# Hybrid RG-LRU and short-convolution layer with top-4 mixture of experts

A Trainium2 kernel in raw Bass, and a series of changes to it. Each change is traced through the code, then its result is given.

The input projection runs as 56 weight pieces through rings of four slots: the sync queue loads `raw`, ScalarE's `split_high` stores the rounded part in `w_hi`, and VectorE's `split_low` stores the remainder in `w_lo`. TensorE multiplies each piece with the equally split `x_hi` and `x_lo` as three products into one PSUM bank, and ScalarE takes the bank with bias and activation. VectorE walks eight column blocks `c` of seven pieces each, doing the convolutions and the gated recurrence and calling `ahead(j)` to split pieces in advance. The counting semaphores `raw_in`, `hi_ok`, `lo_ok`, `proj_done` and `proj_taken` order the four queues, and the counts follow the pieces: `raw_in` rises by 16 a load, and `proj_taken` starts with eight counts for the `x_hi` copies. Later stages project out, normalise, route tokens to four of 32 experts and stream expert weights through a ring of eleven slots.

## The inputs

The reference program's inputs, by name, type and shape:

~~~text
x_prompt: float32 [1, 256, 1024]
x_sample: float32 [8, 8, 1024]
state_rglru_h: float32 [1, 8, 1024]
state_rglru_conv: float32 [1, 8, 3, 1024]
state_shortconv: float32 [1, 8, 2, 1024]
w_in: float32 [1, 1024, 7168]
b_in: float32 [1, 7168]
conv_a_w: float32 [1, 4, 1024]
conv_a_b: float32 [1, 1024]
lru_wa: float32 [1, 16, 64, 64]
lru_ba: float32 [1, 1024]
lru_wx: float32 [1, 16, 64, 64]
lru_bx: float32 [1, 1024]
lru_lambda: float32 [1, 1024]
conv_b_w: float32 [1, 3, 1024]
w_out: float32 [1, 1024, 1024]
ln1_g: float32 [1, 1024]
ln1_b: float32 [1, 1024]
router_w: float32 [1, 1024, 32]
router_b: float32 [1, 32]
w_gu: float32 [1, 32, 1024, 2048]
b_gu: float32 [1, 32, 2048]
w_down: float32 [1, 32, 1024, 1024]
b_down: float32 [1, 32, 1024]
ln2_g: float32 [1, 1024]
ln2_b: float32 [1, 1024]
~~~

## The kernel

This version passes the check below. Parts that the changes do not touch are left out, as marked.

~~~python
from contextlib import ExitStack
import concourse.bass as bass
from concourse import mybir
P = 128
D = 1024
KC = D // P
SEQ, DB, DS = 256, 8, 8
NS = DB * DS
T = SEQ + NS
TILES = [(0, P), (P, P), (2 * P, NS)]
IN_W = 7 * D
NP = 7 * KC
RING = 4
SLOTS, UNITS = 11, 6
HALVED = (0, 1, 2, 4, 10)
SLOT_OF = (2, 0, 1, 4, 3, 5, 6, 7, 8, 9, 10)
FREED, SPLIT = SLOTS, SLOTS + 4
WIDE = 4 * D
LOOP = 14
ALONE = (0, LOOP, LOOP + 2)
AHEAD, FIRST_X = 3, 3
NE, TOPK, FF = 32, 4, 1024
ROWS = 64
MAX_EXTRA = T * TOPK // ROWS
NB = (T + ROWS - 1) // ROWS
HALF = 512
ALPHA = 2.0 ** 0.25
EPS = 1e-5
LIMIT, SW_ALPHA = 7.0, 1.702
XA, GA, BG, CG, V, MA, MB = range(7)
ORDER = [XA, CG, V, GA, BG, MA, MB]
CAW, CAB, LBA, LBX, LAM, CBW, BIN = 0, 32, 40, 48, 56, 64, 88
NPRM = BIN + 7 * KC
ALU = mybir.AluOpType
ACT = mybir.ActivationFunctionType
AX_X = mybir.AxisListType.X
F32 = mybir.dt.float32
F32R = mybir.dt.float32r
I32 = mybir.dt.int32
U32 = mybir.dt.uint32
ds = bass.ds
XB, TB, CB = 2, 3, (4, 6, 4)
NEXT_LAST = ((1, 6), (0, 4), (2, 2))
LAST_SUMS = ((1, 6), (0, 4), (2, 0))
T_ORDER = (2, 0, 1)
XT_BANK = {2: 5, 0: 0, 1: 2}
LG_BANK = {2: 4, 0: 5, 1: 0}
PREV, LIST = LOOP - 1, 24
LOWEST, HIGHEST = -3.0e38, 3.0e38
class Chain:
    def __init__(self, eng, sem):
        self.eng, self.sem, self.n, self.off = eng, sem, 0, 0
    def __call__(self, ins):
        ins.then_inc(self.sem, 1)
        self.n += 1
        self.eng.wait_ge(self.sem, self.off + self.n)
def hybrid_layer(nc, x_prompt, x_sample, state_h, state_conv, state_sc, w_in, b_in, conv_a_w,
                 conv_a_b, lru_wa, lru_ba, lru_wx, lru_bx, lru_lambda, conv_b_w, w_out, ln1_g,
                 ln1_b, router_w, router_b, w_gu, b_gu, w_down, b_down, ln2_g, ln2_b,
                 y_prompt, y_sample, h_prompt, conv_prompt, sc_prompt, h_sample, conv_sample,
                 sc_sample):
    ctx = ExitStack()
    with ctx:
        def sb(name, shape, dt=F32):
            return ctx.enter_context(nc.sbuf_tensor(name, shape, dt))
        def sem(name):
            return ctx.enter_context(nc.semaphore(name))
        base = -(-nc.sbuf_base // 32) * 32
        size = (nc.sbuf_usable_end - base) // 32 * 32
        ctx.enter_context(nc.sbuf_tensor("arena", [P, size // 4], F32))
        slot = 4 * WIDE
        XT, X1 = SLOTS * slot, SLOTS * slot + 12 * D
        MID = X1 + 12 * D
        MID_SIZE = 10 * D
        at = [MID + MID_SIZE]
        def place(name, shape, offset, dt=F32):
            return nc.alloc_sbuf_tensor_at(name, shape, dt, offset=base + offset)
        def small_tile(name, shape, dt=F32):
            n = 4
            for d in shape[1:]:
                n *= d
            at[0] += -(-n // 32) * 32
            assert at[0] <= size, at[0] - size
            return place(name, shape, at[0] - -(-n // 32) * 32, dt)
        ring = place("ring", [P, 2 * SLOTS, WIDE // 2], 0)
        raw = place("raw", [P, RING, KC, P], 8 * slot)
        w_hi = place("w_hi", [P, RING, KC, P], 9 * slot, F32R)
        w_lo = place("w_lo", [P, RING, KC, P], 4 * slot, F32R)
        dsm = place("dsm", [P, 2 * D], 7 * slot + 8 * D)
        bias_raw = place("bias_raw", [P, 3 * HALF], 2 * slot)[:, :]
        dat = [0]
        def in_dsm(n):
            dat[0] += n
            assert dat[0] <= 2 * D
            return dsm[:, dat[0] - n:dat[0]]
# ... lines 96 to 108 left out
        st_rows = x1[:, 2, :]
        x_hi = place("x_hi", [P, KC, T], 6 * slot, F32R)
        x_lo = place("x_lo", [P, KC, T], 6 * slot + 10 * D, F32R)
        ln_b = place("ln_b", [P, D], 7 * slot)[:, :]
        ln_g = place("ln_g", [P, D], 7 * slot + 4 * D)[:, :]
# ... lines 114 to 140 left out
        PS = ctx.enter_context(nc.psum_tensor("PS", [P, 8, HALF], F32))
# ... lines 142 to 148 left out
        def halves(ap):
            return ap.rearrange("p (a n) -> p a n", a=2)
        def pr(t):
            return t[:, 0:SEQ]
        def sm(t):
            return t[:, SEQ:T].rearrange("p (b s) -> p b s", b=DB)
# ... lines 155 to 157 left out
        def y_rows(a, low):
            first = ROWS * (a ^ low)
            return ys[first:first + ROWS, a, :]
# ... lines 161 to 169 left out
        def route(n):
            rat[0] += n
            assert rat[0] <= D
            return x_tok[:, 2, rat[0] - n:rat[0]]
# ... lines 174 to 186 left out
        x_in = [sem(f"x_in{t}") for t in range(3)]
        prm_in, st_in, wab_in, misc_in, ln_in = (sem(n) for n in
                                                 ("prm_in", "st_in", "wab_in", "misc_in", "ln_in"))
        raw_in = [sem(f"raw_in{j}") for j in range(RING)]
        hi_ok, lo_ok = sem("hi_ok"), sem("lo_ok")
        wout_in = [sem(f"wout_in{j}") for j in range(4)]
        bias_in, bias_hi, bias_ok = sem("bias_in"), sem("bias_hi"), sem("bias_ok")
        ln2_in = sem("ln2_in")
        last_in = [sem(f"last_in{h}") for h in range(4)]
        unit_in = [sem(f"unit_in{s}") for s in range(SLOTS)]
        freed_in, split_in = sem("freed_in"), sem("split_in")
        const_ok, zero_ok, pool_own = sem("const_ok"), sem("zero_ok"), sem("pool_own")
        x_turned, prm_turned, st_turned = sem("x_turned"), sem("prm_turned"), sem("st_turned")
        proj_done, proj_taken = sem("proj_done"), sem("proj_taken")
        gates_done, gates_taken = sem("gates_done"), sem("gates_taken")
        wcur_ok = sem("wcur_ok")
        prm_ok = sem("prm_ok")
        xa_free, cv_free, xc_ok, block_ok = sem("xa_free"), sem("cv_free"), sem("xc_ok"), sem("block_ok")
        t_ok, sq_ok = sem("t_ok"), sem("sq_ok")
        xlo_ok = sem("xlo_ok")
        wout_done, shifted = sem("wout_done"), sem("shifted")
        mixhi_ok, mixlo_ok, outhi_ok, outlo_ok = (sem(n) for n in ("mixhi_ok", "mixlo_ok", "outhi_ok", "outlo_ok"))
        first_read, first_free = sem("first_read"), sem("first_free")
        so_turned, so_ok = sem("so_turned"), sem("so_ok")
        var_ok, std_ok, x1_ok = sem("var_ok"), sem("std_ok"), sem("x1_ok")
        x1_turned, x1T_ok, lg_done, lg_taken = (sem(n) for n in ("x1_turned", "x1T_ok", "lg_done", "lg_taken"))
        top_ok, exp_ok = sem("top_ok"), sem("exp_ok")
        mask_ok, rank_done, gate_ok = sem("mask_ok"), sem("rank_done"), sem("gate_ok")
        consts_r, cnt_done, pad_ok = sem("consts_r"), sem("cnt_done"), sem("pad_ok")
        pos_ok, pos_turned, posT_ok = sem("pos_ok"), sem("pos_turned"), sem("posT_ok")
        tab_ok, tab_done, items_ok = sem("tab_ok"), sem("tab_done"), sem("items_ok")
        oh_ok = sem("oh_ok")
        xg_done, xg_ok, tx_done, xgT_ok = (sem(n) for n in ("xg_done", "xg_ok", "tx_done", "xgT_ok"))
        spread_done, ohT_ok = sem("spread_done"), sem("ohT_ok")
        used = sem("used")
        gm_ok, th_ok, h_ok, ht_done, hT_ok, yhi_ok, ylo_ok = (
            sem(n) for n in ("gm_ok", "th_ok", "h_ok", "ht_done", "hT_ok", "yhi_ok", "ylo_ok"))
        c_done, c_taken = sem("c_done"), sem("c_taken")
        out_ok, out_sem, so_out = sem("out_ok"), sem("out_sem"), sem("so_out")
        sum_ok, mean_ok, square_ok, spread2_ok, root_ok = (
            sem(n) for n in ("sum_ok", "mean_ok", "square_ok", "spread2_ok", "root_ok"))
        dve_own, dve_end = sem("dve_own"), sem("dve_end")
        block = ctx.enter_context(nc.Block())
        win_v = w_in[0].rearrange("(k p) n -> p k n", p=P)
        wout_v = w_out[0].rearrange("(k p) n -> p k n", p=P)
        def out_rows(j):
            return ring[:, (4, 7, 16, 17)[j], :].rearrange("p (k n) -> p k n", k=2)
        HALF_K = KC // 2
        out_hi = place("out_hi", [P, HALF_K, D], 4 * slot, F32R)
        out_lo2 = [place(f"out_lo{j}", [P, 2, D], (2 * slot, 3 * slot + slot // 2)[j], F32R) for j in range(2)]
        def out_lo(k):
            return out_lo2[k // 2][:, k % 2, :]
        def half_of(n, h):
            if n == 0:
                return ring[:, 5 + h, :]
            if n == 4 and h == 0:
                return x_tok[:, 0:2, :].rearrange("p a n -> p (a n)")
            return ring[:, 2 * SLOT_OF[n % SLOTS] + h, :]
        def rows_at(n):
            return [half_of(n, k // 2)[:, k % 2 * D:(k % 2 + 1) * D] for k in range(4)]
        mix_s = place("mix_s", [P, 2, 2, HALF_K, P], X1, F32R)
        def mix_of(t):
            return mixT[:, 0:HALF_K, t * P:(t + 1) * P]
# ... lines 250 to 252 left out
        def placed(n):
            e, u = n // UNITS, n % UNITS
            if e < NE - 2:
                return e, u
            n -= UNITS * (NE - 2)
            return (NE - 2 + n // 4, n % 4) if n < 8 else (NE - 2 + (n - 8) // 2, 4 + n % 2)
        def landed(n, it):
            twice = 2 if (n - UNITS * LOOP) % SLOTS < 2 * UNITS - SLOTS else 1
            return it * (16 * twice) + 16 * (n // SLOTS + 1 + (n % SLOTS in HALVED))
        def rows_in(i):
            return i + 1 if i < LOOP + 2 else i + 2
        @block.sync
        def _(sp):
            def load_piece(q):
                if q >= RING:
                    sp.wait_ge(lo_ok, q - RING + 1)
                col = ORDER[q % 7] * D + (q // 7) * P
                sp.dma_start(raw[:, q % RING], win_v[:, :, col:col + P]).then_inc(raw_in[q % RING], 16)
            def rows_of_unit(n, e):
                first, u = placed(n)
                e = ds(first if e is None else e, 1)
                if u < 4:
                    return 2, w_gu[0, e, 2 * u * P:2 * (u + 1) * P, :].rearrange("a (p j) n -> p (a j) n", j=2)
                u -= 4
                return 4, w_down[0, e, 4 * u * P:4 * (u + 1) * P, :].rearrange("a (p j) n -> p (a j) n", j=4)
            def load_unit(n, e=None):
                k, src = rows_of_unit(n, e)
                h = 2 * SLOT_OF[n % SLOTS]
                sp.dma_start(ring[:, h:h + 2, :].rearrange("p h (j n) -> p (h j) n", j=k // 2), src)\
                  .then_inc(unit_in[n % SLOTS], 16)
            def load_half(n, j):
                k, src = rows_of_unit(n, None)
                k //= 2
                return sp.dma_start(half_of(n, j).rearrange("p (j n) -> p j n", j=k), src[:, j * k:(j + 1) * k, :])
# ... lines 287 to 291 left out
            for src, n in ((conv_a_w, 32), (conv_a_b, 8), (lru_ba, 8), (lru_bx, 8), (lru_lambda, 8), (conv_b_w, 24)):
                v = src[0] if n > 8 else src
                sp.dma_start(vrows[rows:rows + n, 0, :], v.rearrange("a (c p) -> (a c) p", p=P)).then_inc(prm_in, 16)
                rows += n
# ... lines 296 to 301 left out
            sp.wait_ge(zero_ok, 1)
            for a, w in enumerate((lru_wa, lru_wx)):
                for j in range(2):
                    sp.dma_start(wab[64 * j:64 * j + 64, a, :, 64 * j:64 * j + 64],
# ... lines 306 to 315 left out
            def load_out(j):
                sp.dma_start(out_rows(j), wout_v[:, 2 * j:2 * j + 2, :]).then_inc(wout_in[j], 16)
# ... lines 318 to 332 left out
            for j in range(2, 4):
                sp.wait_ge(lo_ok, NP - 6 + 2 * j)
                load_out(j)
            sp.wait_ge(proj_done, NP)
            sp.dma_start(ln_b, ln1_b[0:1, :].to_broadcast([P, D])).then_inc(ln_in, 16)
            load_unit(6)
# ... lines 339 to 352 left out
            for n in range(SLOTS, UNITS * (LOOP + 2)):
# ... lines 354 to 357 left out
                elif n == SPLIT:
                    load_half(n, 1).then_inc(unit_in[4], 16)
                else:
                    load_unit(n)
            sp.wait_ge(items_ok, 1)
            n_loop = sp.value_load(pairs[0:1, 0:1], min_val=1, max_val=1 + MAX_EXTRA // 2)
            n_more = sp.value_load(pairs[0:1, 1:2], min_val=0, max_val=MAX_EXTRA // 2)
            with sp.If(n_loop > 1):
                with sp.Fori(1, n_loop) as it:
                    for s in range(2):
                        e = sp.value_load(items[0:1, 0, ds(2 * it + (s + 1), 1)], min_val=0, max_val=NE - 1)
                        for u in range(UNITS):
                            j = UNITS * s + u
                            before = (j - SLOTS if j >= SLOTS else
                                      j - 2 * UNITS if j >= 2 * UNITS - SLOTS else j + SLOTS - 2 * UNITS)
                            sp.wait_ge(used, it * (2 * UNITS) + (UNITS * LOOP + before + 1))
                            load_unit(UNITS * LOOP + j, e)
# ... lines 375 to 383 left out
            sp.dma_start(ln2b, ln2_b[0:1, :].to_broadcast([P, D])).then_inc(ln2_in, 16)
            for q, (t, _) in enumerate(LAST_SUMS):
                t0, n = TILES[t]
                sp.wait_ge(out_ok, q + 1)
                dst = y_prompt[0, t0:t0 + n, :] if t < 2 else y_sample.rearrange("b s d -> (b s) d")
                sp.dma_start(dst, x1[0:n, t, :]).then_inc(out_sem, 16)
            sp.wait_ge(out_sem, 48)
# ... lines 391 to 407 left out
        def _(act):
            def split_high(q):
                act.wait_ge(raw_in[q % RING], 16 * (q // RING + 1))
                if q >= RING:
                    act.wait_ge(proj_done, q - RING + 1)
                act.activation(w_hi[:, q % RING], raw[:, q % RING], ACT.Copy).then_inc(hi_ok, 1)
            act.dma_start(x_tok[0:NS, 2, :], x_sample.rearrange("b s d -> (b s) d")).then_inc(x_in[2], 16)
            for k in range(KC):
                if k == FIRST_X:
                    split_high(0)
                act.wait_ge(x_turned, k + 1)
                act.activation(x_hi[:, k, :], PS[:, k, 0:T], ACT.Copy).then_inc(proj_taken, 1)
            for q in range(1, AHEAD):
                split_high(q)
            act.wait_ge(prm_turned, 1)
            act.activation(prm, PS[:, 6, 0:NPRM], ACT.Copy).then_inc(gates_taken, 1)
            act.wait_ge(st_turned, 1)
            act.activation(stT, PS[:, 7, 0:KC * 48].rearrange("p (k r) -> p k r", k=KC), ACT.Copy)\
               .then_inc(gates_taken, 1)
            split_high(AHEAD)
            act.wait_ge(prm_ok, 1)
            act.activation(spt[:, 0, :], spt[:, 1, :], ACT.Exp, scale=-1.0).then_inc(prm_ok, 1)
            for q in range(NP):
                c, j = q // 7, q % 7
                m = ORDER[j]
                bias = prm[:, BIN + m * KC + c:BIN + m * KC + c + 1]
                if 0 < q < NP - AHEAD:
                    split_high(q + AHEAD)
                if q == 5:
                    act.wait_ge(prm_ok, 3)
                if q == 8:
                    act.wait_ge(bias_in, 128)
                    act.activation(bias4[:, :, :].rearrange("p b n -> p (b n)"), bias_raw, ACT.Copy)\
                       .then_inc(bias_hi, 1)
                act.wait_ge(proj_done, q + 1)
                ps = PS[:, j % 6, 0:T]
                if m == XA:
                    act.wait_ge(xa_free, c + 1)
                    act.activation(xa_p[:, 3:259], pr(ps), ACT.Identity, bias=bias)
                    act.activation(xa_s[:, :, 3:11], sm(ps), ACT.Identity, bias=bias).then_inc(proj_taken, 1)
                elif m in (CG, V, BG):
                    if m == CG:
                        act.wait_ge(block_ok, c + 1)
                    act.activation({CG: cgt, V: vt, BG: bgt}[m], ps, ACT.Identity, bias=bias).then_inc(proj_taken, 1)
                elif m == GA:
                    act.activation(gel, ps, ACT.Gelu_apprx_tanh, bias=bias).then_inc(proj_taken, 1)
                else:
                    dst, o = (tma, c) if m == MA else (tmb, KC + c)
                    act.activation(dst, ps, ACT.Tanh, bias=bhalf[:, o:o + 1], scale=0.5).then_inc(proj_taken, 1)
                if j == 6:
                    act.wait_ge(gates_done, 2 * c + 2)
                    act.activation(ti, PS[:, 7, 0:T], ACT.Tanh, bias=ghalf[:, KC + c:KC + c + 1], scale=0.5)\
                       .then_inc(gates_taken, 1)
                    act.activation(tr, PS[:, 6, 0:T], ACT.Tanh, bias=ghalf[:, c:c + 1], scale=0.5)\
                       .then_inc(gates_taken, 1)
                    act.wait_ge(gates_taken, 2 * c + 4)
                    act.activation(tr, tr, ACT.Tanh, bias=sp2[:, c:c + 1], scale=sp2[:, c:c + 1]).then_inc(t_ok, 1)
                    act.wait_ge(t_ok, c + 1)
                    act.activation(sq, tr, ACT.Sqrt).then_inc(sq_ok, 1)
            def turned(q):
                t0, n = TILES[T_ORDER[q]]
                act.wait_ge(x1_turned, q + 1)
                b = XT_BANK[T_ORDER[q]]
                if n == P:
                    src = PS[:, b:b + 2, :].rearrange("p a (k m) -> p (a k) m", m=P)
                else:
                    src = PS[:, b, :].rearrange("p (k m) -> p k m", m=n)
                act.activation(xT[:, :, t0:t0 + n], src, ACT.Copy).then_inc(x1T_ok, 1)
            act.wait_ge(wcur_ok, KC)
            act.wait_ge(block_ok, HALF_K + 1)
            for t in range(2):
                act.activation(mix_s[:, t, 0], mix_of(t), ACT.Copy).then_inc(mixhi_ok, 1)
            act.wait_ge(proj_done, NP)
            for k in range(HALF_K):
                act.wait_ge(wout_in[k // 2], 16)
                act.activation(out_hi[:, k, :], out_rows(k // 2)[:, k % 2, :], ACT.Copy).then_inc(outhi_ok, 1)
            act.wait_ge(wout_done, 1)
            act.activation(x1[0:NS, 2, HALF:D], PS[64:64 + NS, 4, :], ACT.Copy).then_inc(shifted, 1)
            for q, t in enumerate(T_ORDER):
                n = TILES[t][1]
                act.wait_ge(var_ok, q + 1)
# ... lines 489 to 503 left out
            def take_xg(count):
                act.wait_ge(xg_done, count)
                act.activation(xg_sb, PS[:, XB, :], ACT.Copy).then_inc(xg_ok, 1)
            def take_xgT(count):
                act.wait_ge(tx_done, count)
                act.activation(xgT_f, PS[:, TB, :], ACT.Copy).then_inc(xgT_ok, 1)
# ... lines 510 to 555 left out
            for missing, bank in ((2, XB), (0, 1)):
                act.wait_ge(used, 2 * UNITS * n_more + (UNITS * NE - missing))
                for a in range(2):
                    act.activation(y_rows(a, 0), PS[64 * a:64 * a + 64, bank, :], ACT.Copy).then_inc(yhi_ok, 1)
            for q, (t, _) in enumerate(LAST_SUMS):
                n = TILES[t][1]
                act.wait_ge(sum_ok, q + 1)
# ... lines 563 to 570 left out
        def _(pe):
            mm = pe.matmul
            def keep_warm(n, bank):
                for _ in range(n):
                    mm(PS[:, bank, :], ones_r[:, :], bias4[:, 0, :], start=True, stop=True)
            def keep_busy(n, bank):
                for _ in range(n):
                    mm(PS[:, bank, 0:P], ones[:, :], ones[:, :], start=True, stop=True)
            pe.wait_ge(const_ok, 1)
            keep_busy(12, 7)
            pe.wait_ge(const_ok, 5)
            def turn_tokens(t, k):
                t0, n = TILES[t]
                return pe.transpose(PS[:, k, t0:t0 + n], x_tok[0:n, t, k * P:(k + 1) * P], ident[0:n, 0:n])
            pe.wait_ge(x_in[0], 16)
            for k in range(KC):
                turn_tokens(0, k)
            pe.wait_ge(x_in[2], 16)
            pe.wait_ge(x_in[1], 16)
            for k in range(KC):
                turn_tokens(2, k)
                turn_tokens(1, k).then_inc(x_turned, 1)
            def turn_rows():
                pe.wait_ge(prm_in, 112)
                pe.transpose(PS[:, 6, 0:BIN], vrows[0:BIN, 0, :], ident[0:BIN, 0:BIN])
                pe.transpose(PS[:, 6, BIN:NPRM], vrows[0:7 * KC, 1, :], ident[0:7 * KC, 0:7 * KC])\
                  .then_inc(prm_turned, 1)
                pe.wait_ge(st_in, 48)
                for k in range(KC):
                    last = pe.transpose(PS[:, 7, k * 48:(k + 1) * 48], st_rows[0:48, k * P:(k + 1) * P],
                                        ident[0:48, 0:48])
                last.then_inc(st_turned, 1)
            for q in range(NP):
                c, j = q // 7, q % 7
                pe.wait_ge(lo_ok, q + 1)
                if q > 0:
                    pe.wait_ge(proj_taken, 7 * c + {0: 8, 6: 9}.get(j, j + 2))
                for k in range(KC):
                    if q == 0:
                        pe.wait_ge(xlo_ok, k + 1)
                    for n, (w, x) in enumerate(((w_hi, x_hi), (w_hi, x_lo), (w_lo, x_hi))):
                        last = mm(PS[:, j % 6, 0:T], w[:, q % RING, k, :], x[:, k, :],
                                  start=(k == 0 and n == 0), stop=(k == KC - 1 and n == 2))
                last.then_inc(proj_done, 1)
                if q == 0:
                    turn_rows()
                if j == 6:
                    pe.wait_ge(wcur_ok, c + 1)
                    pe.wait_ge(xc_ok, c + 1)
                    pe.wait_ge(gates_taken, 2 * c + 2)
                    for a in range(2):
                        mm(PS[:, 6 + a, 0:T], wcur[:, a, :], xc, start=True, stop=True).then_inc(gates_done, 1)
            pe.wait_ge(proj_taken, KC + 7 * KC)
            def project(t, a, ks):
                t0, n = TILES[t]
                out = PS[64 * a:64 * a + n, 4, :] if t == 2 else PS[0:n, 2 * t + a, :]
                first, final = {2: (0, KC - 1), 0: (HALF_K, -1), 1: (-1, KC - 1)}[t]
                for k in ks:
                    last = mm(out, mixT[:, k, t0:t0 + n], out_rows(k // 2)[:, k % 2, a * HALF:(a + 1) * HALF],
                              start=(k == first), stop=(k == final))
                return last
            def project_split(t, a):
                cols = slice(a * HALF, (a + 1) * HALF)
                for k in range(HALF_K):
                    pe.wait_ge(outlo_ok, k + 1)
                    for n, (x, w) in enumerate(((0, out_hi[:, k, :]), (1, out_hi[:, k, :]), (0, out_lo(k)))):
                        last = mm(PS[:, 2 * t + a, :], mix_s[:, t, x, k, :], w[:, cols],
                                  start=(t == 1 and k == 0 and n == 0), stop=(t == 0 and k == HALF_K - 1 and n == 2))
                return last
            for k in range(KC - 1):
# ... lines 641 to 662 left out
            def turn_x1(q, half=None):
                n = TILES[T_ORDER[q]][1]
                pe.wait_ge(x1_ok, q + 1 + (half or 0))
                for k in range(KC) if half is None else range(4 * half, 4 * half + 4):
                    b = XT_BANK[T_ORDER[q]] + (k * n) // HALF
                    o = (k * n) % HALF
                    last = pe.transpose(PS[:, b, o:o + n], x1[0:n, T_ORDER[q], k * P:(k + 1) * P], ident[0:n, 0:n])
                last.then_inc(x1_turned, 1)
            def logits(q):
                t = T_ORDER[q]
                t0, n = TILES[t]
                out = PS[0:n, LG_BANK[t], t * NE:(t + 2) * NE]
                mm(out, ones[0:1, 0:n], rb[0:1, :], start=True, stop=False)
                pe.wait_ge(x1T_ok, q + 1)
                for k in range(KC):
                    if q == 2 and k == KC // 2:
                        pe.wait_ge(x1T_ok, q + 2)
                    blocks = min(2, KC - k)
                    last = mm(out[:, 0:blocks * NE], xT[:, k, t0:t0 + n],
                              rw[:, k:k + blocks, :].rearrange("p a e -> p (a e)"), start=False, stop=(k == KC - 1))
                return last
# ... lines 684 to 699 left out
            pe.wait_ge(mask_ok, 1)
            mm(PS[:, 5, 0:3 * NE], upper_r[:, :], mask[:, :, :].rearrange("p t e -> p (t e)"), start=True, stop=False)
            mm(PS[:, 5, NE:3 * NE], ones_r[:, :], mask[:, 0:2, :].rearrange("p t e -> p (t e)"),
               start=False, stop=False)
            mm(PS[:, 5, 2 * NE:3 * NE], ones_r[:, :], mask[:, 0, :], start=False, stop=True).then_inc(rank_done, 1)
            for t in range(3):
                last = mm(PS[:, 4, 3 * NE:4 * NE], ones_r[:, :], mask[:, t, :], start=(t == 0), stop=(t == 2))
            last.then_inc(cnt_done, 1)
            keep_warm(3, 1)
            pe.wait_ge(so_ok, 1)
            def gather(count):
                pe.wait_ge(oh_ok, count)
                for t, (t0, n) in enumerate(TILES):
                    for a in range(2):
                        last = mm(PS[64 * a:64 * a + 64, XB, :], onehot[0:n, t, :],
                                  x1[0:n, t, a * HALF:(a + 1) * HALF], start=(t == 0), stop=(t == 2))
                last.then_inc(xg_done, 1)
            def turn_x(src, done):
                for v in range(2):
                    for j in range(2):
                        last = pe.transpose(PS[:, TB, (2 * v + j) * P:(2 * v + j + 1) * P],
                                            src[:, 2 * P * v + j:2 * P * (v + 1):2], ident[:, :])
                last.then_inc(done, 1)
            def turn_h(src, done):
                for j in range(4):
                    last = pe.transpose(PS[:, TB, j * P:(j + 1) * P], src[:, j:HALF:4], ident[:, :])
                last.then_inc(done, 1)
            def combine(t, par, bank):
                t0, n = TILES[t]
                for a in range(2):
                    last = mm(PS[0:n, bank + a, :], onehotT[:, par, t0:t0 + n], ys[:, a, :], start=True, stop=True)
                last.then_inc(c_done, 1)
            gather(1)
            def turn_tables():
                pe.wait_ge(pos_ok, 1)
                for t, (t0, n) in enumerate(TILES):
                    last = pe.transpose(PS[:, 6, t0:t0 + n], pos4[0:n, t], ident[0:n, 0:n])
                last.then_inc(pos_turned, 1)
                pe.wait_ge(tab_ok, 1)
                for a in range(2):
                    last = mm(PS[0:1, 5, 128 + a * NE:128 + (a + 1) * NE], tabc[:, a:a + 1], ident[:, 0:NE],
                              start=True, stop=True)
                last.then_inc(tab_done, 1)
            def unit(n, it):
                pe.wait_ge(unit_in[n % SLOTS], landed(n, it))
                if n == FREED:
                    pe.wait_ge(freed_in, 16)
                if n == SPLIT:
                    pe.wait_ge(split_in, 16)
                return rows_at(n)
            def chosen(par):
                return esel4[:, par].rearrange("p a r -> p (a r)")
            def add_bias(par):
                for b in range(2):
                    mm(PS[:, b, :], chosen(par), bias4[:, b, :], start=True, stop=False)
            def add_down_bias(par, bank):
                mm(PS[:, bank, :], chosen(par), bias4[:, 2, :], start=True, stop=False)
            def one_expert(i, it):
                s, n = i % 2, UNITS * i
                def sum_up(t):
                    combine(t, 1 - s, CB[t])
# ... lines 761 to 778 left out
                if i == 0:
                    pe.wait_ge(posT_ok, 1)
                mm(PS[:, TB, 0:T], chosen(s), posT4[:, :], start=True, stop=True).then_inc(spread_done, 1)
                if i > 0:
                    pe.wait_ge(ylo_ok, 2 * it + i)
# ... lines 784 to 827 left out
            def gate_up(n):
                for u in range(4):
                    w = unit(n + u, n_more)
                    for j in range(2):
                        for b in range(2):
                            for a in range(2):
                                last = mm(PS[64 * a:64 * a + 64, b, :], xgT[:, 2 * (u % 2) + j, u // 2, :],
                                          w[2 * j + b][:, a * HALF:(a + 1) * HALF],
                                          start=False, stop=(u == 3 and j == 1))
                    last.then_inc(used, 1)
            def spread(s):
                mm(PS[:, TB, 0:T], chosen(s), posT4[:, :], start=True, stop=True).then_inc(spread_done, 1)
            def down(w, h, u, rows, bank):
                for j in rows:
                    for a in range(2):
                        last = mm(PS[64 * a:64 * a + 64, bank, :], h[:, j, u, :],
                                  w[j][:, a * HALF:(a + 1) * HALF], start=False, stop=(u == 1 and j == 3))
                return last
# ... lines 846 to 875 left out
            for u in range(2):
                w = rows_at(n + 10 + u)
                for half in range(2):
                    pe.wait_ge(last_in[2 * u + half], 16)
                    last = down(w, hT_last, u, (2 * half, 2 * half + 1), 1)
                    if u == 0 and half == 1:
                        pe.wait_ge(ylo_ok, twice + i)
                        pe.wait_ge(c_taken, 6 * n_more + 3 * i)
                        for t, bank in NEXT_LAST:
                            combine(t, 0, bank)
                last.then_inc(used, 1)
            for q, (t, bank) in enumerate(LAST_SUMS):
                pe.wait_ge(c_taken, 6 * n_more + (3 * i + q + 1))
            for a in range(2):
                pe.wait_ge(ylo_ok, 2 * n_more + (NE + a))
                for t, bank in LAST_SUMS:
                    t0, n = TILES[t]
                    last = mm(PS[0:n, bank + a, :], onehotT[:, 1, t0:t0 + n], ys[:, a, :], start=True, stop=True)
                    if a == 1:
                        last.then_inc(c_done, 1)
        @block.vector
        def _(dve):
# ... lines 898 to 900 left out
            def split_low(q):
                dve.wait_ge(hi_ok, q + 1)
                dve.tensor_tensor(w_lo[:, q % RING], raw[:, q % RING], w_hi[:, q % RING].bitcast(F32),
                                  ALU.subtract).then_inc(lo_ok, 1)
            dve.wait_ge(const_ok, 3)
            dve.tensor_copy(upper_r[:, :], upper[:, :])
            dve.tensor_copy(ones_r[:, :], ones[:, :]).then_inc(consts_r, 1)
            for k in range(KC):
                if k == FIRST_X:
                    split_low(0)
                dve.wait_ge(proj_taken, k + 1)
                dve.tensor_tensor(x_lo[:, k, :], PS[:, k, 0:T], x_hi[:, k, :].bitcast(F32), ALU.subtract)\
                   .then_inc(xlo_ok, 1)
            for q in range(1, AHEAD):
                split_low(q)
            dve.wait_ge(gates_taken, 1)
# ... lines 917 to 922 left out
            link(dve.tensor_scalar(sp2, q, 0.0, None, ALU.max))
            split_low(AHEAD)
            dve.wait_ge(prm_ok, 2)
            link(dve.tensor_scalar(s1, ez, 2.0, None, ALU.add))
# ... lines 927 to 937 left out
            def par(col, c):
                return prm[:, ds(c + col, 1)]
            def stt(out, in0, scalar, in1, op0, op1):
                return dve.scalar_tensor_tensor(out=out, in0=in0, scalar=scalar, in1=in1, op0=op0, op1=op1)
            def bias_low(c, a):
                if c == 1:
                    dve.wait_ge(bias_hi, 1)
                rows = slice(64 * a + 32, 64 * a + 64)
                part = bias4[rows, c - 1, :]
                return dve.tensor_tensor(part, bias_raw[rows, (c - 1) * HALF:c * HALF], part.bitcast(F32), ALU.subtract)
            dve.wait_ge(wab_in, 64)
            for c in range(KC):
                def ahead(j):
                    if 7 * c + j < NP:
                        split_low(7 * c + j)
                def taken(j):
                    dve.wait_ge(proj_taken, c * 7 + (KC + j))
                def state(lo, n):
                    return stT[:, ds(c, 1), lo:lo + n].rearrange("p a r -> p (a r)")
                def rows_of(lo, n):
                    return so[:, ds(c, 1), lo:lo + n].rearrange("p a r -> p (a r)")
                def by_seq(ap, j):
                    return ap.rearrange("p (b j) -> p b j", j=j)
                dve.tensor_copy(wcur[:, :, :], wab[:, :, ds(c, 1), :].rearrange("p a c n -> p (a c) n"))\
                   .then_inc(wcur_ok, 1)
                link(dve.tensor_copy(xa_s[:, :, 0:3], by_seq(state(8, 24), 3)))
                ahead(4)
                taken(1)
                dve.tensor_scalar(pr(xc), xa_p[:, 0:SEQ], par(CAW, c), par(CAB, c), ALU.mult, ALU.add)
                link(dve.tensor_scalar(sm(xc), xa_s[:, :, 0:DS], par(CAW, c), par(CAB, c), ALU.mult, ALU.add))
                for j in range(1, 4):
                    stt(pr(xc), xa_p[:, j:j + SEQ], par(CAW + 8 * j, c), pr(xc), ALU.mult, ALU.add)
                    last = stt(sm(xc), xa_s[:, :, j:j + DS], par(CAW + 8 * j, c), sm(xc), ALU.mult, ALU.add)
                    if j < 3:
                        link(last)
                last.then_inc(xc_ok, 1)
                dve.tensor_copy(rows_of(9, 3), xa_p[:, SEQ:SEQ + 3])
                dve.tensor_copy(by_seq(rows_of(12, 24), 3), xa_s[:, :, DS:DS + 3]).then_inc(xa_free, 1)
                dve.tensor_copy(cv_s[:, :, 0:2], by_seq(state(32, 16), 2))
                ahead(5)
                taken(3)
                dve.tensor_tensor(cv_p[:, 2:2 + SEQ], pr(cgt), pr(vt), ALU.mult)
                link(dve.tensor_tensor(cv_s[:, :, 2:2 + DS], sm(cgt), sm(vt), ALU.mult))
                dve.tensor_scalar(pr(uc), cv_p[:, 0:SEQ], par(CBW, c), None, ALU.mult)
                link(dve.tensor_scalar(sm(uc), cv_s[:, :, 0:DS], par(CBW, c), None, ALU.mult))
                for j in range(1, 3):
                    stt(pr(uc), cv_p[:, j:j + SEQ], par(CBW + 8 * j, c), pr(uc), ALU.mult, ALU.add)
                    link(stt(sm(uc), cv_s[:, :, j:j + DS], par(CBW + 8 * j, c), sm(uc), ALU.mult, ALU.add))
                dve.tensor_copy(rows_of(36, 2), cv_p[:, SEQ:SEQ + 2])
                link(dve.tensor_copy(by_seq(rows_of(38, 16), 2), cv_s[:, :, DS:DS + 2]))
                for j in range(6, 10):
                    ahead(j)
                if 1 <= c <= 3:
                    bias_low(c, 0)
                taken(7)
                link(stt(tmb, tmb, 1.0, bgt, ALU.add, ALU.mult))
                link(dve.tensor_tensor(tmb, tmb, uc, ALU.mult))
                link(stt(tma, tma, 1.0, gel, ALU.add, ALU.mult))
                dve.wait_ge(t_ok, c + 1)
                dve.wait_ge(xc_ok, c + 1)
                stt(ti, ti, 1.0, xc, ALU.add, ALU.mult)
                link(dve.tensor_scalar(aa, tr, 1.0, None, ALU.add))
                if 1 <= c <= 3:
                    last = bias_low(c, 1)
                    if c == 3:
                        last.then_inc(bias_ok, 1)
                ahead(10)
                link(dve.reciprocal(rr, aa))
                dve.wait_ge(sq_ok, c + 1)
                dve.tensor_scalar(aa, rr, 2.0, -1.0, ALU.mult, ALU.add)
                link(dve.tensor_tensor(sq, sq, rr, ALU.mult))
                link(dve.tensor_tensor(ti, ti, sq, ALU.mult))
# ... lines 1010 to 1018 left out
            def statistics(t, n, src, h):
                link(dve.bn_stats(stat[0:n, t, h, :], src[:, h, :]))
            def normalise(t, n, src, count, g, b):
                link(dve.bn_aggr(mv[0:n, t, 0:2], stat[0:n, t, :, :]))
                dve.tensor_scalar(mv[0:n, t, 2:3], mv[0:n, t, 1:2], (4 if count < 3 else 1) * EPS, None, ALU.add)\
                   .then_inc(var_ok, 1)
                dve.wait_ge(var_ok, count + 1)
# ... lines 1026 to 1061 left out
            dve.wait_ge(ln_in, 32)
            for q, t in enumerate(T_ORDER):
                n = TILES[t][1]
                if q == 2:
                    constants()
                for h in range(2):
                    dve.wait_ge(wout_done, {2: 1, 0: 3, 1: 4 + h}[t])
                    cols = slice(h * HALF, (h + 1) * HALF)
                    if t == 2 and h == 1:
                        dve.wait_ge(shifted, 1)
                        mixed = x1[0:n, t, cols]
                    else:
                        mixed = PS[0:n, 2 * t + h, :]
                    link(stt(x1[0:n, t, cols], x_tok[0:n, t, cols], 2 * ALPHA, mixed, ALU.mult, ALU.add))
                    statistics(t, n, halves(x1[0:n, t, :]), h)
                normalise(t, n, halves(x1[0:n, t, :]), q, ln_g, ln_b).then_inc(x1_ok, 1)
            dve.wait_ge(x1_ok, 4)
            for q, t in enumerate(T_ORDER):
                n = TILES[t][1]
                dve.wait_ge(lg_done, q + 1)
# ... lines 1082 to 1091 left out
            def choose(par, e):
                return dve.tensor_copy(esel4[:, par], where4[:, :, ds(e, 1)].to_broadcast([P, 2, ROWS]))
# ... lines 1094 to 1098 left out
            def pick(par, e, b=None):
                for t in range(3):
                    if b is None:
                        last = dve.tensor_scalar(onehot[:, t, :], iota, posm[:, t, e:e + 1], None, ALU.is_equal)
                    else:
                        last = dve.tensor_scalar(onehot[:, t, :], iota, shift[:, ds(b, 1)], posm[:, t, ds(e, 1)],
                                                 ALU.add, ALU.is_equal)
                if par is not None:
                    last = choose(par, e)
                last.then_inc(oh_ok, 1)
# ... lines 1109 to 1139 left out
            def add(t, e, count, bank):
                n = TILES[t][1]
                dve.wait_ge(c_done, count - 3)
                return stt(halves(y_acc[0:n, t, :]), PS[0:n, bank:bank + 2, :], gate[0:n, t, ds(e, 1)],
                           halves(y_acc[0:n, t, :]), ALU.mult, ALU.add)
            def listed(i):
                return dve.value_load(items[0:1, 0, ds(i, 1)], min_val=0, max_val=NE - 1)
            def part(i):
                return dve.value_load(items[0:1, 1, ds(i, 1)], min_val=0, max_val=NB)
            def begin(t):
                n = TILES[t][1]
                return dve.tensor_scalar(y_acc[0:n, t, :], x1[0:n, t, :], ALPHA, None, ALU.mult)
            def low_part(count, bank=XB, halfway=False):
                for a in range(2):
                    dve.wait_ge(yhi_ok, count * 2 + (a - 1))
                    last = dve.tensor_tensor(y_rows(a, 1), PS[64 * a:64 * a + 64, bank, :], y_rows(a, 0).bitcast(F32),
                                             ALU.subtract)
                    if a == 1 or halfway:
                        last.then_inc(ylo_ok, 1)
# ... lines 1159 to 1201 left out
            def activate(s, units, count, h):
                dve.wait_ge(used, 2 * UNITS * n_more + units)
                dve.tensor_scalar(gm, gm, LIMIT, None, ALU.min).then_inc(gm_ok, 1)
                link(dve.tensor_scalar(up, up, LIMIT, -LIMIT, ALU.min, ALU.max))
                dve.wait_ge(spread_done, count)
                dve.tensor_scalar(onehotT[:, s, :], PS[:, TB, 0:T], row_at[:, 0:1], None, ALU.is_equal)\
                   .then_inc(ohT_ok, 1)
                dve.wait_ge(th_ok, count)
                link(stt(h, h, 1.0, gm, ALU.add, ALU.mult))
                stt(h, up, 1.0, h, ALU.add, ALU.mult).then_inc(h_ok, 1)
# ... lines 1212 to 1249 left out
_INS = ["x_prompt", "x_sample", "state_rglru_h", "state_rglru_conv", "state_shortconv", "w_in", "b_in", "conv_a_w",
        "conv_a_b", "lru_wa", "lru_ba", "lru_wx", "lru_bx", "lru_lambda", "conv_b_w", "w_out", "ln1_g", "ln1_b",
        "router_w", "router_b", "w_gu", "b_gu", "w_down", "b_down", "ln2_g", "ln2_b"]
_OUTS = [(1, SEQ, D), (DB, DS, D), (1, 1, D), (1, 1, 3, D), (1, 1, 2, D), (1, DB, D), (1, DB, 3, D), (1, DB, 2, D)]
def kernel(**inputs):
# ... lines 1255 to 1260 left out
    for name in _INS:
        a = _np.ascontiguousarray(inputs[name])
        arrays[f"in_{name}"] = a
        args.append(nc.dram_tensor(f"in_{name}", a.shape, _mybir.dt.from_np(a.dtype), kind="ExternalInput").ap())
    for i, shape in enumerate(_OUTS):
        args.append(nc.dram_tensor(f"out_{i}", shape, _mybir.dt.float32, kind="ExternalOutput").ap())
# ... lines 1267 to 1270 left out
~~~

## The check

Each version is built for the chip and then run in the instruction-level simulator with its race detector on. The run must end, and the outputs must be finite and agree with the reference within bounds. A version can fail by a data race (a PSUM bank conflict among them), a semaphore race, a deadlock, NaN or inf, wrong values, a read of memory that it has not written, or a refusal by the build. The simulator fills memory that was never written with NaN and refuses most reads of bytes that still belong to an earlier tile.

## Change 1, to the kernel above

~~~diff
--- before.py
+++ after.py
@@ -431,7 +431,7 @@
                 c, j = q // 7, q % 7
                 m = ORDER[j]
                 bias = prm[:, BIN + m * KC + c:BIN + m * KC + c + 1]
-                if 0 < q < NP - AHEAD:
+                if 0 < q < NP - AHEAD and q != 6:
                     split_high(q + AHEAD)
                 if q == 5:
                     act.wait_ge(prm_ok, 3)
@@ -464,6 +464,8 @@
                     act.activation(tr, tr, ACT.Tanh, bias=sp2[:, c:c + 1], scale=sp2[:, c:c + 1]).then_inc(t_ok, 1)
                     act.wait_ge(t_ok, c + 1)
                     act.activation(sq, tr, ACT.Sqrt).then_inc(sq_ok, 1)
+                if q == 6:
+                    split_high(q + AHEAD)
             def turned(q):
                 t0, n = TILES[T_ORDER[q]]
                 act.wait_ge(x1_turned, q + 1)
@@ -602,15 +604,25 @@
                 last.then_inc(st_turned, 1)
             for q in range(NP):
                 c, j = q // 7, q % 7
-                pe.wait_ge(lo_ok, q + 1)
+                pe.wait_ge(hi_ok if q == 0 else lo_ok, q + 1)
                 if q > 0:
                     pe.wait_ge(proj_taken, 7 * c + {0: 8, 6: 9}.get(j, j + 2))
-                for k in range(KC):
-                    if q == 0:
-                        pe.wait_ge(xlo_ok, k + 1)
-                    for n, (w, x) in enumerate(((w_hi, x_hi), (w_hi, x_lo), (w_lo, x_hi))):
-                        last = mm(PS[:, j % 6, 0:T], w[:, q % RING, k, :], x[:, k, :],
-                                  start=(k == 0 and n == 0), stop=(k == KC - 1 and n == 2))
+                parts = (w_hi, x_hi), (w_hi, x_lo), (w_lo, x_hi)
+                if q == 0:
+                    pe.wait_ge(xlo_ok, 1)
+                    for n, (w, x) in enumerate(parts):
+                        if n == 2:
+                            pe.wait_ge(lo_ok, 1)
+                        for k in range(KC):
+                            if n < 2:
+                                pe.wait_ge((proj_taken, xlo_ok)[n], k + 1)
+                            last = mm(PS[:, 0, 0:T], w[:, 0, k, :], x[:, k, :], start=(k == 0 and n == 0),
+                                      stop=(k == KC - 1 and n == 2))
+                else:
+                    for k in range(KC):
+                        for n, (w, x) in enumerate(parts):
+                            last = mm(PS[:, j % 6, 0:T], w[:, q % RING, k, :], x[:, k, :],
+                                      start=(k == 0 and n == 0), stop=(k == KC - 1 and n == 2))
                 last.then_inc(proj_done, 1)
                 if q == 0:
                     turn_rows()
~~~

The change moves `split_high(9)` on the scalar queue to the end of the `q == 6` step, and runs piece 0's matmuls as three passes over `k` with separate waits. Two things are to be checked: whether `hi_ok` can reach 10 without a step that itself waits behind `split_low(9)`, and whether each pass of piece 0 waits for the `w_hi`, `x_hi`, `x_lo` and `w_lo` it reads.

`split_low(9)` waits for `hi_ok` 10, now raised by the last instruction of scalar step 6. Ahead of it that step waits for `proj_done` 7, `gates_done` 2 and its own `gates_taken` and `t_ok`. Piece 6's matmuls need `lo_ok` 7, from `split_low(6)`; the gate matmuls need `wcur_ok` 1 and `xc_ok` 1. VectorE raises all three before `ahead(9)`. `split_high(9)` itself needs `proj_done` 6 and the load that waits for `lo_ok` 6. No wait in the step stands behind `split_low(9)`, and `split_high(10)` still follows in step 7.

In piece 0, `hi_ok` 1 covers `w_hi` slot 0. `xlo_ok` 1 means both readers of bank 0 are done, since that subtraction itself waits for `proj_taken` 1. Pass 0 waits for `proj_taken` k + 1, raised by the copy into `x_hi[:, k, :]`. Pass 1 waits for `xlo_ok` k + 1, and pass 2 for `lo_ok` 1. The single `start` comes first, so all 24 products accumulate. Pass 1 ends at `xlo_ok` 8, which frees banks 6 and 7 for `turn_rows()`.

Verdict: it passes the check.

Result: the version passed the check.

## Change 2, on top of change 1

~~~diff
--- before.py
+++ after.py
@@ -987,6 +987,7 @@
                 dve.tensor_copy(by_seq(rows_of(12, 24), 3), xa_s[:, :, DS:DS + 3]).then_inc(xa_free, 1)
                 dve.tensor_copy(cv_s[:, :, 0:2], by_seq(state(32, 16), 2))
                 ahead(5)
+                ahead(6)
                 taken(3)
                 dve.tensor_tensor(cv_p[:, 2:2 + SEQ], pr(cgt), pr(vt), ALU.mult)
                 link(dve.tensor_tensor(cv_s[:, :, 2:2 + DS], sm(cgt), sm(vt), ALU.mult))
@@ -997,7 +998,7 @@
                     link(stt(sm(uc), cv_s[:, :, j:j + DS], par(CBW + 8 * j, c), sm(uc), ALU.mult, ALU.add))
                 dve.tensor_copy(rows_of(36, 2), cv_p[:, SEQ:SEQ + 2])
                 link(dve.tensor_copy(by_seq(rows_of(38, 16), 2), cv_s[:, :, DS:DS + 2]))
-                for j in range(6, 10):
+                for j in range(7, 10):
                     ahead(j)
                 if 1 <= c <= 3:
                     bias_low(c, 0)
~~~

The change moves the vector engine's `ahead(6)` in each column block from the later loop to directly after `ahead(5)`, before `taken(3)`. Two things are to be checked: whether `hi_ok` can reach `7 * c + 7` before the vector engine does any work after that point, and whether the `w_lo` slot of piece `7 * c + 6` has been fully read when the earlier `split_low` writes it.

`split_low(7 * c + 6)` waits for `hi_ok` 7c + 7, raised by the `split_high` at the head of scalar step 7c + 3; the largest such step, 52, is below `NP - AHEAD`. To get there ScalarE finishes steps 7c to 7c + 2, which the next vector wait, `taken(3)`, demands as well with `proj_taken` 7c + 11. The `split_high` adds `proj_done` 7c + 3, which step 7c + 2 has already awaited, and a load that waits for `lo_ok` 7c + 3. Piece 7c + 2 was split as `ahead(9)` of the previous block, or before the loop for c = 0. The `cv` and `uc` instructions now passed over signal only through `link`.

Piece 7c + 6 takes the ring slot that piece 7c + 2 held. Its `split_high` waited for `proj_done` 7c + 3, which piece 7c + 2's last matmul raises, and the Trainium skill's PSUM page says matmuls complete in program order. So `w_lo` there is idle once `hi_ok` arrives. With `range(7, 10)`, each block calls `ahead(4)` to `ahead(10)` once and in order, and `lo_ok` still counts pieces.

Verdict: it passes the check.

Result: the version passed the check.

## Change 3, on top of change 1

~~~diff
--- before.py
+++ after.py
@@ -431,7 +431,7 @@
                 c, j = q // 7, q % 7
                 m = ORDER[j]
                 bias = prm[:, BIN + m * KC + c:BIN + m * KC + c + 1]
-                if 0 < q < NP - AHEAD and q != 6:
+                if 0 < q < NP - AHEAD:
                     split_high(q + AHEAD)
                 if q == 5:
                     act.wait_ge(prm_ok, 3)
@@ -464,8 +464,6 @@
                     act.activation(tr, tr, ACT.Tanh, bias=sp2[:, c:c + 1], scale=sp2[:, c:c + 1]).then_inc(t_ok, 1)
                     act.wait_ge(t_ok, c + 1)
                     act.activation(sq, tr, ACT.Sqrt).then_inc(sq_ok, 1)
-                if q == 6:
-                    split_high(q + AHEAD)
             def turned(q):
                 t0, n = TILES[T_ORDER[q]]
                 act.wait_ge(x1_turned, q + 1)
~~~

The change returns `split_high(9)` to the start of the `q == 6` step on the scalar queue and leaves the reordered piece 0 matmuls in place. Two things are to be checked: whether every piece passes through `split_high` exactly once and in order, so that `hi_ok` counts pieces, and whether `split_high(9)`'s waits on `raw_in` and `proj_done` can be met at that point.

The scalar queue calls `split_high(0)` inside the `x_hi` loop, 1 and 2 after it, `split_high(AHEAD)` for 3, and `split_high(q + AHEAD)` at the head of steps 1 to 52 for pieces 4 to 55. That makes 56 ascending calls, one per piece. The Trainium skill's PSUM page calls ScalarE's queue a strict FIFO, so `hi_ok` n + 1 means piece n is stored. Both kinds of reader agree with that: `split_low(q)` waits for q + 1, and piece 0's matmuls wait for 1.

Slot 1 receives pieces 1, 5 and 9, so `raw_in[1]` 48 is piece 9's own load. `load_piece(9)` waits for `lo_ok` 6, given by `ahead(5)` of block 0. That call needs `hi_ok` 6, from step 2, and stands behind `taken(1)`, which step 0 satisfies. `proj_done` 6 is the count step 5 has just awaited, and it also shows that piece 5's reads of `w_hi` slot 1 are over. Neither wait depends on step 6 or anything after it, so the call completes and the counts stay true.

Verdict: it passes the check.

Result: the version passed the check.

## Change 4, on top of change 1

~~~diff
--- before.py
+++ after.py
@@ -431,7 +431,7 @@
                 c, j = q // 7, q % 7
                 m = ORDER[j]
                 bias = prm[:, BIN + m * KC + c:BIN + m * KC + c + 1]
-                if 0 < q < NP - AHEAD and q != 6:
+                if 0 < q < NP - AHEAD:
                     split_high(q + AHEAD)
                 if q == 5:
                     act.wait_ge(prm_ok, 3)
~~~

The change removes the `q != 6` exclusion from the leading `split_high(q + AHEAD)` and keeps the call at the end of the `q == 6` step. Two things are to be checked: whether `hi_ok` counts each piece once, so that `split_low(q)` starts only after `w_hi` holds piece `q`, and whether `raw` and `w_hi` in piece 9's slot are free at every `split_high(9)` call.

Scalar step 6 now issues `split_high(9)` twice: the head call makes `hi_ok` 10 and the tail call makes it 11, with ten distinct pieces stored. `split_low(10)` waits for 11, so it could read `w_hi` slot 2 before `split_high(10)` in step 7 fills it. That needs the tail call to have completed, so whatever the tail call reads is met earlier.

The head call is ordered: `raw_in[1]` 48 is piece 9's load, and `proj_done` 6 frees `w_hi` slot 1. Its `hi_ok` 10 lets VectorE run `split_low(9)`, raising `lo_ok` to 10. `load_piece(13)` waits for 13 - 4 + 1 = 10 and writes `raw[:, 1]`, raising `raw_in[1]` to 64. The tail call waits for 48 and `proj_done` 6, both long met. In between, step 6's `proj_done` 7 and `gates_done` 2 tie it to VectorE only through `lo_ok` 7, `wcur_ok` 1 and `xc_ok` 1. Nothing orders the tail's read of `raw` slot 1 against piece 13's load. Its store into `w_hi` slot 1 is unordered with `split_low(9)` too, but operands are read before results are stored.

Verdict: it fails with a data race.

Result: the version failed with a data race.

~~~text
RaceCondition: Single-core race (core 0)
READ(raw_50) without proper synchronization with prior op WRITE(raw_50) that updates raw_in1 to 64, but this READ only waited on raw_in1 >= 48. The prior op is SDMA packets on HWDGE queue of SP (qSPDynamicHW) engines 0,1,2,3,4,5,6,7,8,9,10,11,12,13,14,15 (#39 on engine 0).
Prior Instruction I-148 :  SP DMACopy wait:S[lo_ok]>=10 out=[dt.float32@raw_50_set+1024:[[4096, 128], [128, 8], [1, 128]]] in=[dt.float32@in_w_in_set+6272:[[7168, 128], [917504, 8], [1, 128]]] queue=qSPDynamicHW mode=Copy oob_is_err=True cce_op=AluOpType.bypass single_packet=False ant_dge_precooked=True  update:S[raw_in1]+=16
[cut]
~~~

## Change 5, on top of change 2

~~~diff
--- before.py
+++ after.py
@@ -431,7 +431,7 @@
                 c, j = q // 7, q % 7
                 m = ORDER[j]
                 bias = prm[:, BIN + m * KC + c:BIN + m * KC + c + 1]
-                if 0 < q < NP - AHEAD and q != 6:
+                if 0 < q < NP - AHEAD:
                     split_high(q + AHEAD)
                 if q == 5:
                     act.wait_ge(prm_ok, 3)
@@ -987,7 +987,6 @@
                 dve.tensor_copy(by_seq(rows_of(12, 24), 3), xa_s[:, :, DS:DS + 3]).then_inc(xa_free, 1)
                 dve.tensor_copy(cv_s[:, :, 0:2], by_seq(state(32, 16), 2))
                 ahead(5)
-                ahead(6)
                 taken(3)
                 dve.tensor_tensor(cv_p[:, 2:2 + SEQ], pr(cgt), pr(vt), ALU.mult)
                 link(dve.tensor_tensor(cv_s[:, :, 2:2 + DS], sm(cgt), sm(vt), ALU.mult))
~~~

The change removes the vector engine's `ahead(6)` call while the later loop stays at `range(7, 10)`, and removes the `q != 6` exclusion from the leading `split_high`. Two things are to be checked: whether every piece, including `7 * c + 6`, gets one `split_low` so that `lo_ok` reaches each awaited count, and whether `hi_ok` rises once per piece given the call kept at `q == 6`.

Block 0 now splits pieces 4, 5, 7, 8, 9 and 10, so piece 6 is never split. `lo_ok` reaches 7 with `split_low(7)`, and piece 6's matmuls then multiply the remainder of piece 2 still in `w_lo` slot 2. Over eight blocks `lo_ok` ends at 48 at most, while the last piece waits for 56, so the queues would stop in a later block. Block 0 itself still proceeds: step 6 needs `lo_ok` 7 behind `proj_done` 7, and `split_low(7)` raises it.

Step 6 calls `split_high(9)` at its head, making `hi_ok` 10, and again at its tail. The first call releases `split_low(9)`, which reads `w_hi[:, 1]`. The tail call writes `w_hi[:, 1]` after waiting for `raw_in[1]` 48 and `proj_done` 6. Step 6's other waits reach VectorE through piece 6's `lo_ok` 7, that is through `split_low(7)`, and through the earlier `xc_ok`. `split_low(9)` stands two splits later, so its read and the tail's write are unordered. `raw` slot 1 is untouched, because `load_piece(13)` needs `lo_ok` 10 and `split_low(10)` waits for the tail call's own `hi_ok` 11. The write to `w_hi` is a data race.

Verdict: it fails with a data race.

Result: the version failed with a data race.

~~~text
RaceCondition: Single-core race (core 0)
WRITE(w_hi_51) without proper synchronization with prior op READ(w_hi_51) which is DVE instruction #65, but this WRITE is only synchronized with DVE instructions through #63.
Prior Instruction I-6885 : DVE TensorTensor wait:S[hi_ok]>=10 out=[dt.float32r@w_lo_52_set+1024:[[4096, 128], [1, 1024]]] in=[dt.float32@raw_50_set+1024:[[4096, 128], [1, 1024]], dt.float32@w_hi_51_set+1024:[[4096, 128], [1, 1024]]] op=AluOpType.subtract  update:S[lo_ok]++1
Current Instruction I-1089 : ACT Activation wait:S[proj_done]>=6 out=[dt.float32r@w_hi_51_set+1024:[[4096, 128], [1, 1024]]] in=[dt.float32@raw_50_set+1024:[[4096, 128], [1, 1024]], 0, 1, 0] func=ActivationFunctionType.Copy  update:S[hi_ok]++1
~~~

## Change 6, to the kernel above

~~~diff
--- before.py
+++ after.py
@@ -431,7 +431,7 @@
                 c, j = q // 7, q % 7
                 m = ORDER[j]
                 bias = prm[:, BIN + m * KC + c:BIN + m * KC + c + 1]
-                if 0 < q < NP - AHEAD:
+                if 0 < q < NP - AHEAD and q != 6:
                     split_high(q + AHEAD)
                 if q == 5:
                     act.wait_ge(prm_ok, 3)
@@ -464,6 +464,8 @@
                     act.activation(tr, tr, ACT.Tanh, bias=sp2[:, c:c + 1], scale=sp2[:, c:c + 1]).then_inc(t_ok, 1)
                     act.wait_ge(t_ok, c + 1)
                     act.activation(sq, tr, ACT.Sqrt).then_inc(sq_ok, 1)
+                if q == 6:
+                    split_high(q + AHEAD)
             def turned(q):
                 t0, n = TILES[T_ORDER[q]]
                 act.wait_ge(x1_turned, q + 1)
@@ -975,6 +977,7 @@
                 dve.tensor_copy(by_seq(rows_of(12, 24), 3), xa_s[:, :, DS:DS + 3]).then_inc(xa_free, 1)
                 dve.tensor_copy(cv_s[:, :, 0:2], by_seq(state(32, 16), 2))
                 ahead(5)
+                ahead(6)
                 taken(3)
                 dve.tensor_tensor(cv_p[:, 2:2 + SEQ], pr(cgt), pr(vt), ALU.mult)
                 link(dve.tensor_tensor(cv_s[:, :, 2:2 + DS], sm(cgt), sm(vt), ALU.mult))
@@ -985,7 +988,7 @@
                     link(stt(sm(uc), cv_s[:, :, j:j + DS], par(CBW + 8 * j, c), sm(uc), ALU.mult, ALU.add))
                 dve.tensor_copy(rows_of(36, 2), cv_p[:, SEQ:SEQ + 2])
                 link(dve.tensor_copy(by_seq(rows_of(38, 16), 2), cv_s[:, :, DS:DS + 2]))
-                for j in range(6, 10):
+                for j in range(7, 10):
                     ahead(j)
                 if 1 <= c <= 3:
                     bias_low(c, 0)
~~~

The change moves `split_high(9)` to the end of the scalar queue's `q == 6` step and moves `ahead(6)` on the vector engine to before `taken(3)`. Two things are to be checked: whether the scalar queue can finish the `q == 6` step while the vector engine waits for `hi_ok` in `split_low(9)`, and whether `hi_ok` can reach `7 * c + 7` before `taken(3)` in every column block.

When VectorE stands in `split_low(9)`, it has already raised `wcur_ok` to 1, `xc_ok` to 1 and, with pieces 0 to 8 split, `lo_ok` to 9. Scalar step 6 waits for `proj_done` 7, whose matmuls need `lo_ok` 7 and `proj_taken` 9. It then waits for `gates_done` 2, whose matmuls need `wcur_ok` 1, `xc_ok` 1 and `gates_taken` 2, the last from the earlier `prm` and `stT` copies. The `t_ok` wait is on its own increment. The tail `split_high(9)` needs `proj_done` 6 and a load gated by `lo_ok` 6. Every count is available, so `hi_ok` reaches 10.

`ahead(6)` waits for `hi_ok` 7c + 7, raised at the head of scalar step 7c + 3. Steps 7c to 7c + 2 before it are the ones `taken(3)` requires anyway. That `split_high` needs `proj_done` 7c + 3, awaited in step 7c + 2, and a load gated by `lo_ok` 7c + 3, supplied in the previous block or before the loop. The same `proj_done` shows `w_lo`'s slot has been read. `range(7, 10)` keeps one split per piece, in order.

Verdict: it passes the check.

Result: the version passed the check.
